# A change to a kernel

A Trainium2 kernel in raw Bass. Each change is traced through the code before it is run; then its result is given, and at the end why.

## The inputs

From the reference program:

~~~python
D_MODEL = 1024
BATCH = 1
SEQ = 2048
DEPTH = 1
DEC_BATCH = 8
DEC_SEQ = 1
PAST_LEN = 16384
PAGE_SIZE = 128
D_A = D_MODEL // 2
D_B = D_MODEL // 2
D_MIX = D_A + D_B
N_POOL = 4
POOL_WINDOWS = (2, 4, 8, 16)
POOL_GC = D_A // N_POOL
POOL_BUF = max(POOL_WINDOWS) - 1
HEAD_DIM = 128
N_HEADS_B = D_B // HEAD_DIM
D_QKV = 3 * D_B
CONV_K = 4
GDN_CHUNK = 64
D_IN = 2 * D_A + D_QKV + D_B + 2 * N_HEADS_B
EPS = 1e-6
kernel_name = 'hybrid_pool_gdn_decoder_step'
_drawn_inputs = setup_inputs
def setup_inputs(seed: int = 0) -> dict:
    key = jax.random.key(seed)
    ks = jax.random.split(key, 20)
    def nrm(k, shape, s):
        return jax.random.normal(k, shape, jnp.float32) * s
    dt = jnp.exp(jax.random.uniform(ks[16], (DEPTH, N_HEADS_B), jnp.float32, math.log(1e-3), math.log(1e-1)))
    return {
        'x_prompt': nrm(ks[0], (BATCH, SEQ, D_MODEL), 1.0),
        'x_sample': nrm(ks[1], (DEC_BATCH, DEC_SEQ, D_MODEL), 1.0),
        'c_prompt': nrm(ks[2], (BATCH, D_MODEL), 1.0),
        'c_sample': nrm(ks[3], (DEC_BATCH, D_MODEL), 1.0),
        'state_pool': nrm(ks[4], (DEPTH, DEC_BATCH, POOL_BUF, D_A), 1.0),
        'state_conv': nrm(ks[5], (DEPTH, DEC_BATCH, CONV_K - 1, D_QKV), 1.0),
        'state_ssm': nrm(ks[6], (DEPTH, DEC_BATCH, N_HEADS_B, HEAD_DIM, HEAD_DIM), 0.05),
        'w_ada': nrm(ks[7], (DEPTH, D_MODEL, 3 * D_MODEL), 0.1 * D_MODEL ** -0.5),
        'b_ada': nrm(ks[8], (DEPTH, 3 * D_MODEL), 0.01),
        'pre_norm_w': 1.0 + nrm(ks[9], (DEPTH, D_MODEL), 0.05),
        'post_norm_w': 1.0 + nrm(ks[10], (DEPTH, D_MODEL), 0.05),
        'w_in': nrm(ks[11], (DEPTH, D_MODEL, D_IN), D_MODEL ** -0.5),
        'conv_w': nrm(ks[12], (DEPTH, CONV_K, D_QKV), CONV_K ** -0.5),
        'pool_w': nrm(ks[13], (DEPTH, N_POOL, POOL_GC, POOL_GC), POOL_GC ** -0.5),
        'pool_scale': 1.0 + nrm(ks[14], (DEPTH, D_A), 0.05),
        'a_log': jnp.log(jax.random.uniform(ks[15], (DEPTH, N_HEADS_B), jnp.float32, 1.0, 16.0)),
        'dt_bias': dt + jnp.log(-jnp.expm1(-dt)),
        'o_norm_w': 1.0 + nrm(ks[17], (DEPTH, HEAD_DIM), 0.05),
        'w_out': nrm(ks[18], (DEPTH, D_MIX, D_MODEL), D_MIX ** -0.5),
    }
def setup_inputs(seed=0):
    import zlib
    import numpy as np
    out = dict(_drawn_inputs(seed))
    spreads = {}
    factors = {'post_norm_w': 8.0, 'pool_scale': 8.0, 'o_norm_w': 8.0}
    for name, (base, spread) in spreads.items():
        noise = np.random.default_rng([zlib.crc32(name.encode()), seed]).standard_normal(out[name].shape)
        drawn = base * np.exp(spread * noise) if base else spread * noise
        out[name] = __import__('jax').numpy.asarray(drawn.astype(out[name].dtype))
    for name, factor in factors.items():
        out[name] = (out[name] * factor).astype(out[name].dtype)
    return out
~~~

## The kernel

This version passes the check below. Parts that the changes do not touch are left out, as marked.

~~~python
from contextlib import ExitStack
import concourse.bass as bass
from concourse import mybir
F32 = mybir.dt.float32
F32R = mybir.dt.float32r
BF16 = mybir.dt.bfloat16
ALU = mybir.AluOpType
ACT = mybir.ActivationFunctionType
AX = mybir.AxisListType
P = 128
DM = 1024
KT = DM // P
SEQ = 2048
BT = 512
NB = SEQ // BT
C = 128
NC = BT // C
H = 4
NQ = 12
NG = 4
CK = 4
PB = 15
NS = 8
# ... lines 24 to 29 left out
NL = len(LEVELS)
# ... lines 31 to 40 left out
WS = 3
WR = 3
SUBS = 2 * (BS - 2) + 3
TILES = [("z", 0), ("z", 1), ("z", 2), ("z", 3), ("u", 0), ("u", 1), ("u", 2), ("z", 4), ("u", 3), ("z", 5), ("z", 6), ("z", 7)]
# ... lines 45 to 54 left out
    def __init__(self, sem, per, step=1, credit=None, at=0, turns=1):
        self.sem, self.per, self.step = sem, per, step
# ... lines 57 to 83 left out
def pool_after(n):
    if n >= PARTS or n % 8 != 6:
        return None
    kind, z = TILES[n // 8]
    return z - 4 if kind == "z" and z >= 4 else None
# ... lines 89 to 96 stand in the diff
        jobs.append(("sp", t))
        if t and t % 4 == 0:
            jobs.append(("sc", t // 4 - 1))
# ... lines 100 to 103 left out
        if t == GATES + 4:
            jobs.append(("gc", 0))
        if t >= SUMS and t - SUMS < 8:
# ... lines 107 to 112 stand in the diff
    jobs.append(("sb", 0))
    for slot, (c, p, sc, q, parts) in enumerate(PLAN):
# ... lines 115 to 141 left out
    for m in range(8):
        jobs.append(("xf", m))
        if m == 4:
            jobs.append(("so", 1))
        if m >= 2:
            jobs.append(("sp", OUT + m))
# ... lines 148 to 154 stand in the diff
        if kind == "sp":
            banks.append(None)
        elif kind in ("out", "so"):
# ... lines 158 to 162 left out
JOBS, JOB_BANK = psum_jobs()
JOB_AT = {job: n for n, job in enumerate(JOBS)}
# ... lines 165 to 179 left out
def sample_out_steps():
    out = []
    for m in range(9):
# ... lines 183 to 189 stand in the diff
    "act": ["x_sq", "g_tanh", "g_abs", "g_exp", "g_ln", "g_eg", "silu", "z_tanh", "y_sq"],
    "pool": ["rx0", "rx", "half", "rk", "rstd", "ry0", "ry"],
    "dve": (["xn", "h0", "h", "hh", "hl"] + [f"pj{t}" for t in range(4)] + ["g_a", "pj4", "pg0", "pj5"] + ["g_beta", "g_sp", "g_g"] + ["pj6", "pj7", "pj8", "pg1", "pj9", "pj10"]
            + ["g_d0", "g_d1", "pj11", "gvb"] + sample_plan_steps() + sample_out_steps() + ["ys1", "yn", "yr"]),
}
def layer_kernel(nc, a):
    ctx = ExitStack()
    with ctx:
        def sb(name, shape, dt=F32):
            return ctx.enter_context(nc.sbuf_tensor(name, shape, dt))
        def over(name, base, offset, shape, dt=F32):
            return nc.alloc_sbuf_tensor_at(name, shape, dt, offset=base + offset)
# ... lines 202 to 204 left out
        def event(name, per, step=1, credit=None):
            return Event(ctx.enter_context(nc.semaphore(name)), per, step, credit)
# ... lines 207 to 209 left out
        def sem(name):
            return ctx.enter_context(nc.semaphore(name))
        KB = 1024
# ... lines 213 to 230 left out
        rd = region("region_d", 32 * KB)
        hhi = over("hhi", rd, 0, [P, KT, BT], F32R)
# ... lines 233 to 235 left out
        htmp = over("htmp", rf, 0, [P, 2, BT])
# ... lines 237 to 245 left out
        tmpa = sb("tmpa", [P, 2, BT])
        raw = sb("raw", [P, RAW, BT + CK - 1])
        ubuf = sb("ubuf", [P, 2, BT + PB])
        win = sb("win", [P, 2, BT + PB])
        rp = region("region_p", 4 * KB)
        pooled = over("pooled", rp, 0, [P, 2, BT])
# ... lines 252 to 266 left out
        ident = sb("ident", [P, P])
        upper = sb("upper", [P, P])
        ones = sb("ones", [P, P])
        dmask = sb("dmask", [P, P])
        lmask = sb("lmask", [P, NL, P])
        gpw = sb("gpw", [P, DM])
        poolw = sb("poolw", [P, NG, P])
        wgr = sb("wgr", [P, KT, 8])
        wgh = sb("wgh", [P, KT, 8], F32R)
# ... lines 276 to 291 stand in the diff
        ga = sb("ga", [P, NC, H]); gab = sb("gab", [P, NC, H]); gl1 = sb("gl1", [P, NC, H])
# ... lines 293 to 300 left out
        hs = sb("hs", [P, KT, NS])
        g8, gdg, s8 = sb("g8", [NS, 8, H]), sb("gdg", [NS, NS, 2 * H]), sb("s8", [NS, 8])
        xrow = gpw[0:NS, :]
# ... lines 304 to 315 left out
        dl = over("dl", rg, 2688, [P, 4, H, NS])
# ... lines 317 to 326 stand in the diff
            return row.rearrange("p h (b i) -> p h b i", i=BS)
# ... lines 328 to 335 left out
        PREW, PSC, ONW, NEA, DTB = 0, 8, 12, 13, 17
        acc = [ctx.enter_context(nc.psum_tensor(f"acc{i}", [P, BT], F32)) for i in range(2)]
        ring = [ctx.enter_context(nc.psum_tensor(f"ring{i}", [P, BT], F32)) for i in range(BANKS)]
        def bank(kind, n=0):
            return ring[JOB_BANK[JOB_AT[kind, n]]]
# ... lines 341 to 344 left out
        def bc(col, n=C):
# ... lines 346 to 398 left out
        yr_f, ry_0 = event("yr_f", 4), event("ry_0", 1)
        xsq, rx_0, rx_f, xn = event("xsq", 4), event("rx_0", 1), event("rx_f", 1), event("xn", 4)
# ... lines 401 to 415 stand in the diff
        sample_sem = {who: sem("sample_" + who) for who in SAMPLE_STEPS}
        taken = dict.fromkeys(SAMPLE_STEPS, 0)
        def done(who, step):
            return sample_sem[who], SAMPLE_STEPS[who].index(step) + 1
        def step(who, name):
            assert SAMPLE_STEPS[who][taken[who]] == name, (who, name, SAMPLE_STEPS[who][taken[who]])
            taken[who] += 1
            return sample_sem[who], 1
        sample_reader = {"so": lambda n: done("dve", f"ys{n}"), "sp": lambda n: done("dve", f"pj{n}"), "sc": lambda n: done("dve", f"pg{n}"), "sg": lambda n: done("dve", "g_a"),
# ... lines 425 to 439 stand in the diff
            if pk == "out":
# ... lines 441 to 446 stand in the diff
            for ev, m in needs:
                if ev.sem not in latest or ev.rank(m) > latest[ev.sem][0]:
                    latest[ev.sem] = ev.rank(m), ev, m
            for _, ev, m in latest.values():
                eng.wait_ge(*ev(it, m))
        PROLOGUE, LAST = -1, NB - 1
        def tile_reader(eng, it, t):
# ... lines 454 to 458 left out
            else:
                kind, n = tile_kind(t)
                eng.wait_ge(*(z_f if kind == "z" else u_f)(it, n))
        spare = [b for n, b in enumerate(ring) if n not in {JOB_BANK[JOB_AT["xf", m]] for m in range(8)}]
        assert len(spare) == 3
        block = ctx.enter_context(nc.Block())
        @block.sync
# ... lines 466 to 489 stand in the diff
            def keep(t):
                sp.wait_ge(*split_done(t, 1))
                sp.dma_start(kept[t], slot_words(t)).then_inc(w_kept[t % WS], 16)
            def split_tile(t):
                for n in (2 * t, 2 * t + 1):
                    if n >= WR:
                        sp.wait_ge(*split_done(*divmod(n - WR, 2)))
# ... lines 497 to 513 left out
            def blocks_out(it):
                sp.wait_ge(*lt_f(it, NC - 1))
                for b in range(NBK):
# ... lines 517 to 522 stand in the diff
            def blocks_in(it):
# ... lines 524 to 526 left out
                for b in range(NBK):
                    for e in range(2):
# ... lines 529 to 537 stand in the diff
                    sp.dma_start(ssm[:], a["s_ssm"]).then_inc(sm_ssm, 16)
# ... lines 539 to 544 stand in the diff
                            for n in range(WS):
# ... lines 546 to 552 left out
                    if t == SUB_AT - (2 if it else 0):
# ... lines 554 to 559 stand in the diff
                    if r == 0:
# ... lines 561 to 565 left out
# ... lines 566 to 572 stand in the diff
# ... lines 573 to 587 left out
            sp.dma_start(a["ys"], ys[:]).then_inc(out_sem, 16)
# ... lines 589 to 600 left out
        def front_h(act, it, m):
            act.wait_ge(*job["xf"](it, m))
            if m >= 2 or it is not PROLOGUE:
                act.wait_ge(*h_lo(it, m - 2))
            nc.scalar.activation(htmp[:, m % 2], bank("xf", m)[:], ACT.Identity, bias=mod[:, m, 0:1],
                                 scale=amul[:, m, 0:1])
            if m == 0 and it is not PROLOGUE:
                act.wait_ge(*proj(it, OUT - 1))
            nc.scalar.activation(hhi[:, m], bank("xf", m)[:], ACT.Identity, bias=mod[:, m, 0:1],
                                 scale=amul[:, m, 0:1]).then_inc(h_hi.sem, 1)
        @block.scalar
        def _(act):
# ... lines 613 to 629 stand in the diff
                    act.wait_ge(raw_in[n % WR], 16 * (n // WR + 1))
                    if e == 0 and t >= WS:
                        act.wait_ge(*proj(0, t - WS))
# ... lines 633 to 640 stand in the diff
            def tile(it, t):
                act.wait_ge(*proj(it, t))
                if t < NQ:
                    act.wait_ge(*conv(it, t - RAW))
                    act.wait_ge(*hist_out(it, t - RAW))
                    nc.scalar.activation(raw[:, t % RAW, CK - 1:], acc[t % 2][:], ACT.Copy).then_inc(raw_f.sem, 1)
                else:
                    kind, n = tile_kind(t)
                    if kind == "z":
                        if n == 0:
                            act.wait_ge(*job["ss"](it, 7))
                            act.wait_ge(*job["ss"](it, 6))
                        act.wait_ge(*z_f(it, n - 2))
                        nc.scalar.activation(tmpa[:, n % 2], acc[t % 2][:], ACT.Tanh, scale=0.5).then_inc(tanh_f.sem, 1)
# ... lines 655 to 660 stand in the diff
# ... lines 661 to 663 left out
            def square_rows(it, hf, tiles):
                for t in tiles:
                    act.wait_ge(*(outp(it, 3 * hf + t) if t < 3 else proj(it, OUT + 4 * hf + 3)))
                    act.wait_ge(*ysq(it, 4 * hf + t - 1))
# ... lines 668 to 792 left out
        def front_xn(dve, it):
            dve.wait_ge(*rx_f(it, 0))
            for t in range(4):
                nc.vector.tensor_scalar(xb[:, t], xb[:, t], rx[:, t:t + 1], None, ALU.mult).then_inc(xn.sem, 1)
        def front_lo(dve, it, m):
            dve.wait_ge(*h_hi(it, m))
            nc.vector.tensor_tensor(hlo[:, m], htmp[:, m % 2], hhi[:, m].bitcast(F32), ALU.subtract).then_inc(h_lo.sem, 1)
        @block.vector
        def _(dve):
# ... lines 802 to 806 left out
# ... lines 807 to 841 stand in the diff
            dve.wait_ge(*done("dve", "h0"))
            nc.vector.tensor_tensor(hs[:], hs[:], mod[:, 0:8, 1:1 + NS], ALU.add).then_inc(*step("dve", "h"))
            dve.wait_ge(*done("dve", "h"))
# ... lines 845 to 864 stand in the diff
# ... lines 865 to 868 left out
                nc.vector.tensor_scalar(cacc[:, t % 2], r[:, 0:BT], cw[:, t, 0:1], None, ALU.mult).then_inc(conv_a.sem, 1)
# ... lines 870 to 958 left out
                nc.vector.tensor_copy(spt[:, g % WR, j * P:(j + 1) * P], bank("sp", t)[0:2 * NS, 0:P]).then_inc(*step("dve", f"pj{t}"))
# ... lines 960 to 978 left out
                def s(name):
                    return step("dve", name)
# ... lines 981 to 1074 left out
            def sample_out(it, m):
                def s(name):
                    return step("dve", name)
# ... lines 1078 to 1084 left out
                if m >= 1:
                    r = m - 1
                    nc.vector.tensor_tensor(ssm[:, r], ssm[:, r], gvb[:, r, 1].unsqueeze(2).to_broadcast([P, H, P]),
                                            ALU.mult).then_inc(*s(f"se{r}"))
# ... lines 1089 to 1100 stand in the diff
                    if t == GATES:
# ... lines 1102 to 1124 left out
                    if t == GATES + 4:
# ... lines 1126 to 1130 left out
                        dve.wait_ge(*g_ekg(it, -1))
# ... lines 1132 to 1137 stand in the diff
                        dve.wait_ge(*ss_ev(it, 3))
                        nc.vector.tensor_scalar(kk1[:], ssb[:, 0:4].rearrange("p h c -> p c h"), EPS, None, ALU.add).then_inc(k_1.sem, 1)
# ... lines 1140 to 1172 left out
                    nc.vector.tensor_copy(gvb[:].rearrange("p s a h -> p (s a h)"), bank("sb")[:, 0:64]).then_inc(*step("dve", "gvb"))
# ... lines 1174 to 1318 left out
                for t in range(4):
                    dve.wait_ge(*ytok_f(it, 4 + t))
                    nc.vector.scalar_tensor_tensor(out=ytok[:, t], in0=ytok[:, t], scalar=ry[:, t:t + 1], in1=xres[:, t],
                                                   op0=ALU.mult, op1=ALU.add).then_inc(yr_f.sem, 1)
            for it in range(NB):
                block_of(it, last=it == LAST)
            dve.wait_ge(*s_f(LAST, NC - 1))
            dve.wait_ge(*hist_out(LAST, NQ - 1))
            dve.wait_ge(*u_out(LAST, NG - 1))
# ... lines 1328 to 1333 stand in the diff
            nc.vector.tensor_tensor(ys[:], ys[:], xs[:], ALU.add).then_inc(*step("dve", "yr"))
# ... lines 1335 to 1345 left out
        def _(pool):
# ... lines 1347 to 1369 left out
            def u_tile(it, t):
                g = tile_kind(t)[1]
# ... lines 1372 to 1377 stand in the diff
                pool.wait_ge(*u_f(it, g))
                held(pool)
                nc.gpsimd.tensor_copy(uhist[:, g], u[:, BT:BT + PB]).then_inc(u_out.sem, 1)
                src, base = u, g * (g + 1) // 2
                for s in range(g + 1):
                    dst = win[:, (g + g - s) % 2]
# ... lines 1384 to 1392 left out
                    nc.gpsimd.tensor_tensor(dst[:, lo:], src[:, lo:], src[:, lo - (1 << s):BT + PB - (1 << s)],
                                            ALU.add).then_inc(u_add.sem, 1)
                    src = dst
                pool.wait_ge(*u_add(it, base + g))
# ... lines 1397 to 1403 stand in the diff
                    split_lo(it, t)
# ... lines 1405 to 1407 left out
                nc.gpsimd.tensor_scalar(sk0[:], ssb[:, 0:4].rearrange("p h c -> p c h"), EPS, None, ALU.add).then_inc(sk_0.sem, 1)
# ... lines 1409 to 1457 left out
        def front_pe(pe, it, m):
            bank_free(pe, it, "xf", m, (xn, 3))
            for t in range(4):
                last = nc.tensor.transpose(bank("xf", m)[:, t * P:(t + 1) * P], xb[:, t, m * P:(m + 1) * P], ident[:])
            last.then_inc(job["xf"].sem, 1)
        @block.tensor
# ... lines 1464 to 1512 stand in the diff
                for k in ks:
                    if k == 0:
                        if it:
                            pe.wait_ge(*weights_in(it, t))
                        tile_reader(pe, it, t)
                    if not it and k % (KT // 2) == 0:
                        pe.wait_ge(*split_done(t, 2 * k // KT))
                    if t == 0:
                        pe.wait_ge(*h_lo(it, k - 8))
                    nc.tensor.matmul(acc[t % 2][:], w[:, 0, k], hi[:, k], start=(k == 0), stop=False)
                    nc.tensor.matmul(acc[t % 2][:], w[:, 0, k], lo[:, k], start=False, stop=False)
                    last = nc.tensor.matmul(acc[t % 2][:], w[:, 1, k], hi[:, k], start=False, stop=(k == KT - 1))
                if ks[-1] == KT - 1:
                    last.then_inc(proj.sem, 1)
# ... lines 1527 to 1569 left out
                    nc.tensor.matmul(bank("sp", t)[0:2 * NS, 0:P], hs2[:, k], w[:, 0, k], start=(k == 0), stop=False)
                    last = nc.tensor.matmul(bank("sp", t)[0:NS, 0:P], hs2[:, k, 0:NS], w[:, 1, k], start=False, stop=(k == KT - 1))
# ... lines 1572 to 1628 left out
            def sample_state(it, m):
                bank_free(pe, it, "sop", m)
                pe.wait_ge(*done("dve", "krow"))
                for h in range(H):
# ... lines 1633 to 1650 stand in the diff
                            nc.tensor.matmul(bank("gates")[0:8, :], wgh[:, k], hhi[:, k], start=(k == 0), stop=False)
                            nc.tensor.matmul(bank("gates")[0:8, :], wgh[:, k], hlo[:, k], start=False, stop=False)
# ... lines 1653 to 1672 left out
                    if last and t == 2:
                        bank_free(pe, it, "sg")
# ... lines 1675 to 1680 stand in the diff
                        s = slice(c * C, (c + 1) * C)
# ... lines 1682 to 1688 left out
                    nc.tensor.matmul(bank("sb")[:, 0:64], ones[0:NS, :], gdg[:].rearrange("p s e -> p (s e)"), start=True,
                                     stop=True).then_inc(*step("pe", "sb0"))
# ... lines 1691 to 1752 left out
                for m in range(8):
# ... lines 1754 to 1757 left out
                    if m >= 2:
# ... lines 1759 to 1766 stand in the diff
# ... lines 1767 to 1782 left out
    ftab = (2 << np.arange(NG))[:, None] / cnt
    return {
        "x": x,
# ... lines 1786 to 1792 stand in the diff
        "post_w": f("post_norm_w"),
        "conv_w": perm(f("conv_w")[0]).reshape(CK, NQ, P).transpose(2, 1, 0),
# ... lines 1795 to 1838 left out
~~~

## The check

Each version is built for the chip and then run in the instruction-level simulator with its race detector on. The run must end, and the outputs must be finite and agree with the reference within bounds. A version can fail by a data race, a semaphore race, a deadlock, NaN or inf, wrong values, a read of memory that it has not written, or a refusal by the build. The simulator fills memory that was never written with NaN and refuses most reads of bytes that still belong to an earlier tile. The race detector takes semaphore waits and drains, with what follows from them, as order. Queue order serves between TensorE's matmuls and transposes, except in the row-tile case below; on another engine it does not order a compute instruction's write after an earlier compute instruction's read, whatever the distance. It also counts as data races, when nothing orders them, two engines on one PSUM bank and 32-partition quadrant, reads included; two matmuls from different row tiles of one tiling mode into one bank and quadrant; and two Pool instructions in which different Q7 cores both read or both write the same 16 partitions, the cores being counted from each operand's start partition. A wait on an engine's compute instruction covers its earlier compute instructions. Most reads of SBUF or PSUM bytes last written under another tensor's name are refused, padding included.

## Change 1, to the kernel above

~~~diff
--- before.py
+++ after.py
@@ -89,8 +89,11 @@
 SAMPLE_SLOT = {"conv": 1, "square": 2, "sums": 4, "root": 5, "delta": 6, "rows": 8, "mean": 8, "joined": 29, "gate": 30, "pool": 30,
                "pooled": 31, "mixed": 32}
 SAMPLE_JOBS = ("sp", "sc", "so", "sg", "sb", "s2", "kv", "dt", "son", "spl", "sgt", "sop")
-def absent(kind, last):
-    return kind == "xf" if last else kind in SAMPLE_JOBS
+FIRST_JOBS = ("ada", "grow")
+ADA_AT = {3: 0, 7: 1}
+GROW_AT = {5: 0, 9: 1}
+def absent(kind, it):
+    return (kind in FIRST_JOBS and it != 0) or (kind == "xf" if it == NB - 1 else kind in SAMPLE_JOBS)
 def psum_jobs():
     jobs = []
     for t in range(NQ):
@@ -107,6 +110,8 @@
             jobs.append(("ss", t - SUMS))
         if t == 2:
             jobs.append(("sg", 0))
+        jobs += [("ada", ADA_AT[t])] if t in ADA_AT else []
+        jobs += [("grow", GROW_AT[t])] if t in GROW_AT else []
         jobs += [("gb", c) for c in GB_AT.get(t, ())]
         jobs += [("kk", c) for c in KK_AT.get(t, ())]
         jobs += [("qk", c) for c in QK_AT.get(t, ())]
@@ -148,7 +153,6 @@
         if m == 4:
             jobs += [("out", 2), ("out", 3)]
         jobs.append(("sop", m))
-    jobs += [("sgt", 0), ("sgt", 1)]
     banks = [n % BANKS for n in range(early)]
     turn = 0
     for kind, n in jobs[early:]:
@@ -183,7 +187,6 @@
         out += ["krow"] if m == 0 else []
         out += ["ys0"] if m == 4 else []
         out += [f"se{m - 1}", f"sn{m - 1}"] if m else []
-        out += ["gr0", "gr1"] if m == 8 else []
     return out
 SAMPLE_STEPS = {
     "pe": ["hs"] + [f"{kind}{n}" for kind, n in JOBS if kind in SAMPLE_JOBS and kind != "so"],
@@ -276,16 +279,15 @@
         wgl = sb("wgl", [P, KT, 8], F32R)
         cw = sb("cw", [P, NQ, CK])
         vec = sb("vec", [P, 64])
-        bada = sb("bada", [P, 24])
+        bada = sb("bada", [P, 16])
         ftab = sb("ftab", [P, NG, 16])
         cin = sb("cin", [P, KT, 1 + NS])
-        mod = sb("mod", [P, 24, 1 + NS])
+        mod = sb("mod", [P, 16, 1 + NS])
         amul = sb("amul", [P, KT, 1 + NS])
         wada = [over(f"wada{j}", base, off, [P, KT, BT]) for j, (base, off) in enumerate(
             ((rd, 0), (rd, 16 * KB), (ra, 0), (ra, 16 * KB), (rc, 0), (rb, 0)))]
-        rows9 = [t[0:1 + NS, j] for t in (tmpa, htmp, pooled) for j in range(2)]
-        grow = ubuf[0:1].rearrange("p a b -> p (a b)")[:, 0:DM]
-        pwr = win[0:1].rearrange("p a b -> p (a b)")[:, 0:DM]
+        grow = ubuf[0:1 + NS].rearrange("p a b -> p (a b)")[:, 0:DM]
+        pwr = win[0:1 + NS].rearrange("p a b -> p (a b)")[:, 0:DM]
         ssx = sb("ssx", [P, 4]); rx0 = sb("rx0", [P, 4]); rx = sb("rx", [P, 4])
         ssy = sb("ssy", [P, 4, 2]); ry0 = sb("ry0", [P, 4]); ry = sb("ry", [P, 4])
         half = sb("half", [P, 16]); mhalf = sb("mhalf", [P, 16])
@@ -317,10 +319,11 @@
         spw = over("spw", rg, 3200, [P, NS * H])
         drow = over("drow", rh, 0, [NS * H, 2, P])
         krow = over("krow", rd, 0, [NS * H, NS * H, P])
-        xs, pw8, gr8, ys = (over(n, rd, (16 + 4 * j) * KB, [NS, DM]) for j, n in enumerate(("xs", "pw8", "gr8", "ys")))
+        xs, gr8, ys = (over(n, rd, (16 + 4 * j) * KB, [NS, DM]) for j, n in enumerate(("xs", "gr8", "ys")))
         kept = nc.dram_tensor("kept_w", (NW, P, 2 * DM), F32, kind="Internal").ap()
         ltd = nc.dram_tensor("lt_blocks", (NBK, NC * H, BS, BS), F32, kind="Internal").ap()
         xtd = nc.dram_tensor("inverse_blocks", (NBK, NC * H, 2, BS, BS), F32, kind="Internal").ap()
+        gate_rows = nc.dram_tensor("gate_rows", (NS, DM), F32, kind="Internal").ap()
         def md(c):
             return mtb[:, c] if c < 2 else mt2[:, c - 2]
         def diagonal(row):
@@ -401,15 +404,19 @@
         h_hi, h_lo = event("h_hi", 8), event("h_lo", 8)
         per_job = {"gates": 1, "gt": 1, "gc": 1, "ss": 8, "pool": 4, "w": NC * NL, "xx": NC * (NL - 1), "yy": NC * NL,
                    "out": 4, "xf": 8}
-        job = {kind: event("job_" + kind, per_job.get(kind, NC)) for kind in dict.fromkeys(k for k, _ in JOBS)}
+        job = {kind: event("job_" + kind, per_job.get(kind, NC)) for kind in dict.fromkeys(k for k, _ in JOBS)
+               if kind not in FIRST_JOBS}
         reader = {"gates": [g_c], "gt": [g_y, g_t], "gc": [gc_f], "ss": [ss_ev], "pool": [ya_f], "kt": [kt_f], "vt": [rv_f],
                   "gb": [d_1], "kk": [lt_f], "qk": [mt_f], "w": [w_f], "xx": [x_l], "yy": [y_l],
                   "ks": [ks_t], "qs": [ao_f], "u": [u_c], "su": [s_f], "mv": [o_f], "ot": [yb_f],
                   "out": [ytok_f], "xf": [h_hi]}
         s_const, s_prm, s_prm2, s_pre, s_end = (sem(n) for n in ("s_const", "s_prm", "s_prm2", "s_pre", "s_end"))
-        s_cact, s_mod, s_modc, s_rows, s_tr, s_trc, s_row, s_rowc = (sem(n) for n in (
-            "s_cact", "s_mod", "s_modc", "s_rows", "s_tr", "s_trc", "s_row", "s_rowc"))
-        ada_in = [sem(f"ada_in{i}") for i in range(6)]
+        s_cact, s_mod, s_modc, s_trc, s_row, s_rowc = (sem(n) for n in (
+            "s_cact", "s_mod", "s_modc", "s_trc", "s_row", "s_rowc"))
+        s_cin, s_ident, s_half, s_htmp, s_gate, gate_out = (sem(n) for n in (
+            "s_cin", "s_ident", "s_half", "s_htmp", "s_gate", "gate_out"))
+        ada_in = [[sem(f"ada_in{i}_{e}") for e in range(2)] for i in range(4)]
+        gate_in = [sem(f"gate_in{i}") for i in range(2)]
         out_sem = sem("out_sem")
         pool_held, pe_held = sem("pool_held"), sem("pe_held")
         sm_x0, sm_x, sm_st, sm_ssm = (sem(n) for n in ("sm_x0", "sm_x", "sm_st", "sm_ssm"))
@@ -425,15 +432,16 @@
                          "sb": lambda n: done("dve", "gvb"), "s2": lambda n: done("dve", "sst1"),
                          "kv": lambda n: done("dve", "d1"), "dt": lambda n: done("dve", "drow"),
                          "son": lambda n: done("dve", "ms0"), "spl": lambda n: done("dve", "yma"),
-                         "sgt": lambda n: done("dve", f"gr{n}"), "sop": lambda n: done("dve", f"sn{n}")}
+                         "sop": lambda n: done("dve", f"sn{n}")}
+        first_reader = {"ada": lambda n: (s_trc, 2 * n + 1), "grow": lambda n: (s_rowc, n + 1)}
         def bank_free(eng, it, kind, n=0, *needs):
             before, late = JOB_AT[kind, n], False
-            last = it is LAST
+            of = it
             while True:
                 before -= 1
                 if before < 0:
-                    before, late, last = len(JOBS) - 1, True, False
-                if JOB_BANK[before] == JOB_BANK[JOB_AT[kind, n]] and not absent(JOBS[before][0], last):
+                    before, late, of = len(JOBS) - 1, True, it - 1
+                if JOB_BANK[before] == JOB_BANK[JOB_AT[kind, n]] and not absent(JOBS[before][0], of):
                     break
             needs = list(needs)
             pk, pn = JOBS[before]
@@ -441,6 +449,8 @@
                 pn = 4 * (pn // 2) + 2 + pn % 2
             if pk in SAMPLE_JOBS:
                 eng.wait_ge(*sample_reader[pk](pn))
+            elif pk in FIRST_JOBS:
+                eng.wait_ge(*first_reader[pk](pn))
             elif not (late and it is PROLOGUE):
                 needs += [(ev, pn - ev.per if late else pn) for ev in reader[pk]]
             latest = {}
@@ -466,24 +476,20 @@
         def _(sp):
             for ev in (xres_in, y_out):
                 sp.nop().then_inc(ev.sem, ev.per * ev.step)
-            for dst, src in ((ident, a["ident"]), (upper, a["upper"]), (dmask, a["dmask"]), (lmask, a["lmask"])):
-                sp.dma_start(dst[:], src).then_inc(s_const, 16)
-            for dst, src in ((cin, a["c_all"]), (bada, a["b_ada"]), (vec[:, PREW:PREW + 8], a["pre_w"])):
+            def modulation(j):
+                for e in range(2):
+                    cols = slice(e * BT // 2, (e + 1) * BT // 2)
+                    sp.dma_start(wada[j][:, :, cols], a["w_ada"][j][:, :, cols]).then_inc(ada_in[j][e], 16)
+            sp.dma_start(cin[:], a["c_all"]).then_inc(s_cin, 16)
+            modulation(0)
+            modulation(1)
+            for dst, src in ((bada, a["b_ada"][:, 0:16]), (vec[:, PREW:PREW + 8], a["pre_w"])):
                 sp.dma_start(dst[:], src).then_inc(s_prm, 16)
-            sp.dma_start(wada[0][:], a["w_ada"][0]).then_inc(ada_in[0], 16)
+            sp.dma_start(ident[:], a["ident"]).then_inc(s_ident, 16)
             for i in range(4):
                 sp.dma_start(xb[:, i], a["x"][0][:, i]).then_inc(x_in.sem, 16)
+            modulation(2)
             sp.dma_start(xrow, a["xs"]).then_inc(sm_x0, 16)
-            for j in range(1, 4):
-                sp.dma_start(wada[j][:], a["w_ada"][j]).then_inc(ada_in[j], 16)
-            for dst, src in ((vec[:, PSC:PSC + 4], a["pool_scale"]), (vec[:, ONW:ONW + 1], a["o_norm"]),
-                             (vec[:, NEA:NEA + 4], a["a_log"].to_broadcast([P, H])),
-                             (vec[:, DTB:DTB + 4], a["dt_bias"].to_broadcast([P, H])),
-                             (cw, a["conv_w"]), (poolw, a["pool_w"]), (wgr, a["w_gate"]), (ftab, a["ftab"]),
-                             (pwr, a["post_w"]), (grow, a["b_gate"])):
-                sp.dma_start(dst[:], src).then_inc(s_prm2, 16)
-            for j in range(4, 6):
-                sp.dma_start(wada[j][:], a["w_ada"][j]).then_inc(ada_in[j], 16)
             def raw_half(n):
                 t, e = divmod(n, 2)
                 sp.dma_start(wraw[:, n % WR], a["w"][t][:, e * (KT // 2):(e + 1) * (KT // 2)]).then_inc(raw_in[n % WR], 16)
@@ -517,6 +523,9 @@
                     rows = slice(b * BS, (b + 1) * BS)
                     sp.dma_start(ltd[b].rearrange("n m i -> m n i"), lt[rows, :, :, rows].rearrange("p c h i -> p (c h) i")
                                  ).then_inc(lt_out, 16)
+                if it == 0:
+                    sp.wait_ge(s_trc, 4)
+                    sp.dma_start(gate_rows, grow[1:1 + NS]).then_inc(gate_out, 16)
                 sp.wait_ge(lt_out, 16 * NBK * (it + 1))
                 sp.wait_ge(*job["pool"](it, -1))
                 sp.dma_start(lb[:], ltd.rearrange("b n m i -> (b n) m i")).then_inc(lb_in, 16)
@@ -529,9 +538,22 @@
                         sp.dma_start(yx[b * BS:(b + 1) * BS, e], xtd[b][:, e].rearrange("n j i -> j n i")).then_inc(yx_in, 16)
             for n in range(WR):
                 raw_half(n)
+            modulation(3)
+            for dst, src in ((upper, a["upper"]), (dmask, a["dmask"]), (lmask, a["lmask"])):
+                sp.dma_start(dst[:], src).then_inc(s_const, 16)
+            for dst, src in ((vec[:, PSC:PSC + 4], a["pool_scale"]), (vec[:, ONW:ONW + 1], a["o_norm"]),
+                             (vec[:, NEA:NEA + 4], a["a_log"].to_broadcast([P, H])),
+                             (vec[:, DTB:DTB + 4], a["dt_bias"].to_broadcast([P, H])),
+                             (cw, a["conv_w"]), (poolw, a["pool_w"]), (wgr, a["w_gate"]), (ftab, a["ftab"]),
+                             (pwr, a["post_w"].to_broadcast([1 + NS, DM])), (grow, a["b_gate"].to_broadcast([1 + NS, DM]))):
+                sp.dma_start(dst[:], src).then_inc(s_prm2, 16)
+            def gate_quarter(n):
+                j, e = divmod(n, 4)
+                cols = slice(e * P, (e + 1) * P)
+                sp.dma_start(wada[4 + j][:, :, cols], a["w_ada"][4 + j][:, :, cols]).then_inc(gate_in[j], 16)
             def block_of(it, last=False):
-                sp.wait_ge(*job["xf"](it, -1))
                 if last:
+                    sp.wait_ge(*job["xf"](it, -1))
                     sp.wait_ge(*h_lo(it, -1))
                     for dst, src in ((cbuf, a["s_conv"]), (pbuf, a["s_pool"])):
                         sp.dma_start(dst[:], src).then_inc(sm_st, 16)
@@ -539,6 +561,8 @@
                 for t in range(NW):
                     if it == 0:
                         split_tile(t)
+                        if t < 8:
+                            gate_quarter(t)
                         if t == NW - 1:
                             keep(NW - 2)
                             keep(NW - 1)
@@ -554,6 +578,8 @@
                         blocks_out(it)
                     if t == SUB_AT + (1 if it else 3):
                         blocks_in(it)
+                    if t == 4 and not last:
+                        sp.wait_ge(*job["xf"](it, -1))
                     if 4 <= t < 8 and not last:
                         sp.dma_start(xb[:, t - 4], a["x"][it + 1][:, t - 4]).then_inc(x_in.sem, 16)
                     r = t - OUT - (1 if it else 4)
@@ -566,7 +592,8 @@
                 if last:
                     sp.wait_ge(*proj(LAST, OUT - 1))
                     sp.dma_start(xs[:], a["xs"]).then_inc(sm_x, 16)
-                    sp.dma_start(pw8[:], a["post_w"].to_broadcast([NS, DM])).then_inc(sm_x, 16)
+                    sp.wait_ge(gate_out, 16)
+                    sp.dma_start(gr8[:], gate_rows).then_inc(sm_x, 16)
             for it in range(NB):
                 block_of(it, last=it == LAST)
             y_rows(LAST)
@@ -613,17 +640,12 @@
             for ev in (raw_f, silu, sq, g_ab, g_e, g_l, g_t, g_eg, g_ekg, tanh_f, u_f, kt_f, d_e,
                        u_c, o_sq4, yhi_f, ysq):
                 act.nop().then_inc(ev.sem, ev.per)
-            act.wait_ge(s_prm, 48)
+            act.wait_ge(s_cin, 16)
             nc.scalar.activation(cin[:], cin[:], ACT.Silu).then_inc(s_cact, 1)
             front_act(act, PROLOGUE)
             act.wait_ge(sm_x0, 16)
             act.wait_ge(*xsq(PROLOGUE, 3))
             nc.scalar.activation(junk[0:NS, :], xrow, ACT.Square, accum_out=s8[:, 0:1]).then_inc(*step("act", "x_sq"))
-            act.wait_ge(s_prm2, 160)
-            nc.scalar.activation(vec[:, NEA:NEA + 4], vec[:, NEA:NEA + 4], ACT.Exp).then_inc(s_cact, 1)
-            act.wait_ge(s_pre, 5)
-            for m in range(8):
-                front_h(act, PROLOGUE, m)
             def halves_hi(t):
                 for e in range(2):
                     n = 2 * t + e
@@ -633,8 +655,19 @@
                         act.wait_ge(*kept_done(t - WS))
                     nc.scalar.activation(wsl[:, t % WS, 0, e * (KT // 2):(e + 1) * (KT // 2)], wraw[:, n % WR], ACT.Copy
                                          ).then_inc(w_hi, 1)
-            for t in range(WS - 1):
-                halves_hi(t)
+            def first_h(m):
+                act.wait_ge(*job["xf"](PROLOGUE, m))
+                if m >= 2:
+                    act.wait_ge(*h_lo(PROLOGUE, m - 2))
+                nc.scalar.activation(htmp[:, m % 2], bank("xf", m)[:], ACT.Identity, bias=mod[:, m, 0:1],
+                                     scale=amul[:, m, 0:1]).then_inc(s_htmp, 1)
+            for hf in range(2):
+                halves_hi(hf)
+                act.wait_ge(s_half, 3 * (hf + 1))
+                for m in range(4 * hf, 4 * hf + 4):
+                    first_h(m)
+            act.wait_ge(s_prm2, 160)
+            nc.scalar.activation(vec[:, NEA:NEA + 4], vec[:, NEA:NEA + 4], ACT.Exp).then_inc(s_cact, 1)
             def split_hi(it, t):
                 if it == 0 and t + WS - 1 < NW:
                     halves_hi(t + WS - 1)
@@ -655,6 +688,8 @@
                     else:
                         act.wait_ge(*pooled_f(it, n - 2))
                         act.wait_ge(*u_out(it, n - 2))
+                        if it == 0 and n == 0:
+                            act.wait_ge(gate_out, 16)
                         nc.scalar.activation(ubuf[:, n % 2, PB:], acc[t % 2][:], ACT.Copy).then_inc(u_f.sem, 1)
             def split_cols(cols):
                 nc.scalar.activation(yhi[:, 4:8, cols], y32[:, 4:8, cols], ACT.Copy).then_inc(yhi_f.sem, 1)
@@ -807,35 +842,33 @@
             nc.vector.memset(ones[:], 1.0)
             nc.vector.memset(hist[:], 0.0)
             nc.vector.memset(uhist[:], 0.0).then_inc(s_pre, 1)
-            for j in range(4):
-                dve.wait_ge(s_mod, j + 1)
-                nc.vector.tensor_copy(rows9[j], acc[j % 2][0:1 + NS, :]).then_inc(s_rows, 1)
-                if j == 1:
-                    front_xn(dve, PROLOGUE)
-                    dve.wait_ge(*done("pool", "rx"))
-                    nc.vector.tensor_scalar(xrow, xrow, s8[:, 2:3], None, ALU.mult).then_inc(*step("dve", "xn"))
-            dve.wait_ge(s_tr, 1)
-            dve.wait_ge(s_prm, 48)
-            nc.vector.tensor_tensor(mod[:, 0:16], spare[0][:, 0:144].rearrange("p (m s) -> p m s", m=16),
-                                    bada[:, 0:16].unsqueeze(2).to_broadcast([P, 16, 1 + NS]), ALU.add).then_inc(s_pre, 1)
+            front_xn(dve, PROLOGUE)
+            dve.wait_ge(s_prm, 32)
+            for hf in range(2):
+                ms = slice(4 * hf, 4 * hf + 4)
+                for e in range(2):
+                    dve.wait_ge(s_mod, 2 * hf + 2)
+                    of = slice(8 * e + 4 * hf, 8 * e + 4 * hf + 4)
+                    col = 36 * e
+                    nc.vector.tensor_tensor(mod[:, of], spare[hf][:, col:col + 36].rearrange("p (m s) -> p m s", m=4),
+                                            bada[:, of].unsqueeze(2).to_broadcast([P, 4, 1 + NS]), ALU.add).then_inc(s_half, 1)
+                dve.wait_ge(s_half, 3 * hf + 2)
+                nc.vector.scalar_tensor_tensor(out=amul[:, ms], in0=mod[:, 8 + 4 * hf:12 + 4 * hf], scalar=1.0,
+                                               in1=vec[:, PREW + 4 * hf:PREW + 4 * hf + 4].unsqueeze(2).to_broadcast([P, 4, 1 + NS]),
+                                               op0=ALU.add, op1=ALU.mult).then_inc(s_half, 1)
+                for m in range(4 * hf, 4 * hf + 4):
+                    dve.wait_ge(s_htmp, m + 1)
+                    nc.vector.tensor_copy(hhi[:, m], htmp[:, m % 2]).then_inc(h_hi.sem, 1)
+                    front_lo(dve, PROLOGUE, m)
+            dve.wait_ge(*done("pool", "rx"))
+            nc.vector.tensor_scalar(xrow, xrow, s8[:, 2:3], None, ALU.mult).then_inc(*step("dve", "xn"))
+            dve.wait_ge(s_prm2, 160)
+            nc.vector.tensor_copy(wgh[:], wgr[:]).then_inc(s_pre, 1)
             dve.wait_ge(s_pre, 2)
-            nc.vector.tensor_scalar(amul[:], mod[:, 8:16], 1.0, None, ALU.add).then_inc(s_pre, 1)
-            dve.wait_ge(s_pre, 3)
-            nc.vector.tensor_tensor(amul[:], amul[:], vec[:, PREW:PREW + 8].unsqueeze(2).to_broadcast([P, 8, 1 + NS]),
-                                    ALU.mult).then_inc(s_pre, 1)
+            nc.vector.tensor_tensor(wgl[:], wgr[:], wgh[:].bitcast(F32), ALU.subtract).then_inc(s_pre, 1)
             dve.wait_ge(s_cact, 2)
-            dve.wait_ge(s_prm2, 160)
             nc.vector.tensor_scalar(vec[:, NEA:NEA + 4], vec[:, NEA:NEA + 4], -1.0, None, ALU.mult)
             nc.vector.tensor_scalar(vec[:, PSC:PSC + 5], vec[:, PSC:PSC + 5], 0.5, None, ALU.mult)
-            nc.vector.tensor_copy(wgh[:], wgr[:]).then_inc(s_pre, 1)
-            dve.wait_ge(s_pre, 5)
-            nc.vector.tensor_tensor(wgl[:], wgr[:], wgh[:].bitcast(F32), ALU.subtract).then_inc(s_pre, 1)
-            for m in range(8):
-                front_lo(dve, PROLOGUE, m)
-                if m in (4, 7):
-                    j = 4 if m == 4 else 5
-                    dve.wait_ge(s_mod, j + 1)
-                    nc.vector.tensor_copy(rows9[j], acc[j % 2][0:1 + NS, :]).then_inc(s_rows, 1)
             dve.wait_ge(*done("pe", "hs"))
             nc.vector.tensor_tensor(hs[:], spare[2][:, 0:64].rearrange("p (k s) -> p k s", k=KT), amul[:, :, 1:1 + NS],
                                     ALU.mult).then_inc(*step("dve", "h0"))
@@ -845,20 +878,18 @@
             nc.vector.tensor_copy(hs2[:, :, 0:NS], hs[:]).then_inc(*step("dve", "hh"))
             dve.wait_ge(*done("dve", "hh"))
             nc.vector.tensor_tensor(hs2[:, :, NS:], hs[:], hs2[:, :, 0:NS].bitcast(F32), ALU.subtract).then_inc(*step("dve", "hl"))
-            dve.wait_ge(s_const, 64)
+            dve.wait_ge(s_const, 48)
+            dve.wait_ge(s_ident, 16)
             nc.vector.tensor_tensor(pair[:], ident[0:2 * NS, 0:NS], ident[0:2 * NS, NS:2 * NS], ALU.add).then_inc(s_pre, 1)
-            for m in range(2):
+            def gate_row(m):
                 cols = slice(m * BT, (m + 1) * BT)
-                dve.wait_ge(s_rows, 5 + m)
-                nc.vector.tensor_tensor(grow[:, cols], grow[:, cols], rows9[4 + m][0:1], ALU.add).then_inc(s_trc, 1)
+                dve.wait_ge(s_gate, m + 1)
+                nc.vector.tensor_tensor(grow[:, cols], grow[:, cols], bank("ada", m)[0:1 + NS, :], ALU.add).then_inc(s_trc, 1)
                 dve.wait_ge(s_trc, 2 * m + 1)
                 nc.vector.tensor_tensor(grow[:, cols], grow[:, cols], pwr[:, cols], ALU.mult).then_inc(s_trc, 1)
-            dve.wait_ge(s_tr, 2)
-            nc.vector.tensor_tensor(mod[:, 16:24], spare[1][:, 0:72].rearrange("p (m s) -> p m s", m=8),
-                                    bada[:, 16:24].unsqueeze(2).to_broadcast([P, 8, 1 + NS]), ALU.add)
-            for m in range(2):
+            def gate_copy(m):
                 dve.wait_ge(s_row, m + 1)
-                nc.vector.tensor_copy(gpw[:, m * 512:(m + 1) * 512], (spare[2], spare[0])[m][:]).then_inc(s_rowc, 1)
+                nc.vector.tensor_copy(gpw[:, m * BT:(m + 1) * BT], bank("grow", m)[:]).then_inc(s_rowc, 1)
             def convolve(it, t):
                 r = raw[:, t % RAW]
                 dve.wait_ge(*hist_out(it, t - RAW))
@@ -1089,12 +1120,6 @@
                     dve.wait_ge(*done("pe", f"sop{r}"))
                     dve.wait_ge(*done("dve", f"se{r}"))
                     nc.vector.tensor_tensor(ssm[:, r], ssm[:, r], heads(bank("sop", r)), ALU.add).then_inc(*s(f"sn{r}"))
-                if m == 8:
-                    dve.wait_ge(sm_x, 32)
-                    for e in range(2):
-                        dve.wait_ge(*done("pe", f"sgt{e}"))
-                        nc.vector.tensor_tensor(gr8[:, e * 512:(e + 1) * 512], bank("sgt", e)[0:NS, :],
-                                                pw8[:, e * 512:(e + 1) * 512], ALU.mult).then_inc(*s(f"gr{e}"))
             def block_of(it, last=False):
                 for t in range(NQ):
                     convolve(it, t)
@@ -1132,6 +1157,10 @@
                         nc.vector.tensor_tensor(gd[:], gcs[:, 1], gcs[:, 0], ALU.subtract).then_inc(g_d.sem, 1)
                     if SUMS <= t < SUMS + 8:
                         stat(it, t - SUMS)
+                    if it == 0 and t in ADA_AT:
+                        gate_row(ADA_AT[t])
+                    if it == 0 and t in GROW_AT:
+                        gate_copy(GROW_AT[t])
                     for c in GB_AT.get(t, ()):
                         decay(it, c)
                     if t == SUMS + 3:
@@ -1328,6 +1357,7 @@
             dve.nop().then_inc(s_end, 1)
             sample_half(LAST, 1)
             dve.wait_ge(*done("pool", "ry"))
+            dve.wait_ge(sm_x, 32)
             nc.vector.scalar_tensor_tensor(out=ys[:], in0=ys[:], scalar=s8[:, 6:7], in1=gr8[:], op0=ALU.mult,
                                            op1=ALU.mult).then_inc(*step("dve", "yn"))
             dve.wait_ge(*done("dve", "yn"))
@@ -1372,6 +1402,8 @@
                 u = ubuf[:, g % 2]
                 pool.wait_ge(*pooled_f(it, g - 2))
                 pool.wait_ge(*u_out(it, g - 2))
+                if it == 0 and g == 0:
+                    pool.wait_ge(gate_out, 16)
                 held(pool)
                 nc.gpsimd.tensor_copy(u[:, 0:PB], uhist[:, g]).then_inc(u_in.sem, 1)
                 pool.wait_ge(*u_in(it, g))
@@ -1397,7 +1429,7 @@
                 pool.wait_ge(*ftab_f(it, -1))
                 nc.gpsimd.tensor_tensor(src[:, PB:PB + 16], src[:, PB:PB + 16], ftab[:, g], ALU.mult).then_inc(win_f.sem, 1)
             pool.wait_ge(s_prm2, 160)
-            pool.wait_ge(s_const, 64)
+            pool.wait_ge(s_const, 48)
             pool.wait_ge(s_pre, 1)
             def block_of(it, last=False):
                 for t in range(NQ):
@@ -1464,49 +1496,51 @@
         def _(pe):
             for ev in [proj, outp] + [e for k, e in job.items() if k != "xf"]:
                 pe.nop().then_inc(ev.sem, ev.per)
-            pe.wait_ge(s_const, 64)
+            def modulate(j, e):
+                pe.wait_ge(ada_in[j][e], 16)
+                for i in range(2 * e, 2 * e + 2):
+                    for k in range(KT):
+                        last = nc.tensor.matmul(spare[j // 2][:, 36 * (j % 2) + 9 * i:36 * (j % 2) + 9 * i + 9], wada[j][:, k, i * P:(i + 1) * P],
+                                                cin[:, k, :], start=(k == 0), stop=(k == KT - 1))
+                if e:
+                    last.then_inc(s_mod, 1)
+            pe.wait_ge(s_cact, 1)
+            for j in range(3):
+                modulate(j, 0)
+                modulate(j, 1)
+            pe.wait_ge(s_ident, 16)
+            for m in range(3):
+                front_pe(pe, PROLOGUE, m)
+            modulate(3, 0)
+            front_pe(pe, PROLOGUE, 3)
+            modulate(3, 1)
+            for m in range(4, 7):
+                front_pe(pe, PROLOGUE, m)
             pe.wait_ge(s_pre, 1)
-            pe.wait_ge(s_cact, 1)
-            def turn_rows(j, dst, col):
-                pe.wait_ge(s_rows, j + 1)
-                for i in range(4):
-                    last = nc.tensor.transpose(dst[:, col + 9 * i:col + 9 * (i + 1)], rows9[j][:, i * P:(i + 1) * P],
-                                               ident[0:1 + NS, 0:1 + NS])
-                return last
-            for j in range(6):
-                pe.wait_ge(ada_in[j], 16)
-                if j >= 2:
-                    pe.wait_ge(s_rows, j - 1)
+            def gate_rows_of(j):
+                pe.wait_ge(gate_in[j], 64)
+                bank_free(pe, 0, "ada", j)
                 for k in range(KT):
-                    last = nc.tensor.matmul(acc[j % 2][0:1 + NS, :], cin[:, k, :], wada[j][:, k], start=(k == 0),
+                    last = nc.tensor.matmul(bank("ada", j)[0:1 + NS, :], cin[:, k, :], wada[4 + j][:, k], start=(k == 0),
                                             stop=(k == KT - 1))
-                last.then_inc(s_mod, 1)
-                if 1 <= j <= 3:
-                    turn_rows(j - 1, spare[0], (j - 1) * 36)
-                if j == 2:
-                    for m in range(3):
-                        front_pe(pe, PROLOGUE, m)
-                if j == 3:
-                    turn_rows(3, spare[0], 108).then_inc(s_tr, 1)
-                    pe.wait_ge(*done("dve", "xn"))
-                    for k in range(KT):
-                        last = nc.tensor.transpose(spare[2][:, k * NS:(k + 1) * NS], xrow[:, k * P:(k + 1) * P], ident[0:NS, 0:NS])
-                    last.then_inc(*step("pe", "hs"))
-                    for m in range(3, 5):
-                        front_pe(pe, PROLOGUE, m)
-                if j == 4:
-                    for m in range(5, 8):
-                        front_pe(pe, PROLOGUE, m)
-            turn_rows(4, spare[1], 0)
-            turn_rows(5, spare[1], 36).then_inc(s_tr, 1)
-            pe.wait_ge(s_pre, 2)
-            pe.wait_ge(*done("dve", "h"))
-            for m in range(2):
+                last.then_inc(s_gate, 1)
+            def gate_rows_spread(m):
+                bank_free(pe, 0, "grow", m)
                 pe.wait_ge(s_trc, 2 * m + 2)
-                nc.tensor.matmul((spare[2], spare[0])[m][:], ones[0:1, :], grow[0:1, m * 512:(m + 1) * 512], start=True,
+                nc.tensor.matmul(bank("grow", m)[:], ones[0:1, :], grow[0:1, m * BT:(m + 1) * BT], start=True,
                                  stop=True).then_inc(s_row, 1)
-            pe.wait_ge(s_rowc, 2)
-            pe.wait_ge(*done("dve", "hl"))
+            def first_tile():
+                for k in range(4):
+                    tile(0, 0, k)
+                front_pe(pe, PROLOGUE, 7)
+                for k in range(4, KT):
+                    tile(0, 0, k)
+                pe.wait_ge(*done("dve", "xn"))
+                for k in range(KT):
+                    last = nc.tensor.transpose(spare[2][:, k * NS:(k + 1) * NS], xrow[:, k * P:(k + 1) * P], ident[0:NS, 0:NS])
+                last.then_inc(*step("pe", "hs"))
+                pe.wait_ge(s_pre, 4)
+                pe.wait_ge(s_const, 48)
             def tile(it, t, part=None):
                 hi, lo, w = hhi, hlo, wsl[:, slot(it, t)]
                 ks = range(KT) if part is None else range(part, part + 1)
@@ -1633,18 +1667,16 @@
                     last = nc.tensor.matmul(bank("sop", m)[:, h * P:(h + 1) * P], krow[:, m * H + h], drow[:, 1], start=True,
                                             stop=True)
                 last.then_inc(*step("pe", f"sop{m}"))
-            def sample_rows(it, kind, what):
-                for m in range(8):
-                    if m % 4 == 0:
-                        bank_free(pe, it, kind, m // 4)
-                    last = nc.tensor.transpose(bank(kind, m // 4)[0:NS, (m % 4) * P:(m % 4 + 1) * P], what(m), ident[:])
-                    if m % 4 == 3:
-                        last.then_inc(*step("pe", f"{kind}{m // 4}"))
             def block_of(it, last=False):
                 for t in range(NQ):
                     if last:
+                        if t == 0:
+                            pe.wait_ge(*done("dve", "hl"))
                         sample_tile(it, t)
-                    tile(it, t)
+                    if it == 0 and t == 0:
+                        first_tile()
+                    else:
+                        tile(it, t)
                     if t == GATES:
                         bank_free(pe, it, "gates")
                         for k in range(KT):
@@ -1675,6 +1707,10 @@
                         for k in range(KT):
                             mm = nc.tensor.matmul(bank("sg")[0:NS, 0:8], hs[:, k], wgr[:, k], start=(k == 0), stop=(k == KT - 1))
                         mm.then_inc(*step("pe", "sg0"))
+                    if it == 0 and t in ADA_AT:
+                        gate_rows_of(ADA_AT[t])
+                    if it == 0 and t in GROW_AT:
+                        gate_rows_spread(GROW_AT[t])
                     for c in GB_AT.get(t, ()):
                         four(it, "gb", c, lambda h: gg[:, c, h:h + 1].to_broadcast([P, C]), lambda h: upper[:], (g_g, 0))
                     for c in KK_AT.get(t, ()):
@@ -1759,8 +1795,6 @@
                         out_tile(it, m)
                     if last:
                         sample_state(it, m)
-                if last:
-                    sample_rows(it, "sgt", lambda e: mod[:, 16 + e, 1:1 + NS])
             for it in range(NB):
                 block_of(it, last=it == LAST)
 def layouts(i):
@@ -1786,7 +1820,7 @@
         "c_all": np.concatenate([f("c_prompt"), f("c_sample")]).T.reshape(KT, P, 1 + NS).transpose(1, 0, 2),
         "w": np.concatenate([tiles(np.concatenate([k, q, v, zb, za, u], 1))[order], w_out]),
         "w_gate": w_in[:, 3072:].reshape(KT, P, 8).transpose(1, 0, 2),
-        "w_ada": f("w_ada")[0].reshape(KT, P, 6, BT).transpose(2, 1, 0, 3),
+        "w_ada": f("w_ada")[0].reshape(KT, P, 6, BT).transpose(2, 1, 0, 3)[[0, 2, 1, 3, 4, 5]],
         "b_ada": f("b_ada")[0].reshape(24, P).T,
         "b_gate": f("b_ada")[:, 2 * DM:],
         "pre_w": f("pre_norm_w")[0].reshape(KT, P).T,
~~~

### Trace

1. Hunks in order.
- Job list: `absent` takes the block number; `ada` and `grow` become jobs at t=3,7 and t=5,9; `sgt` goes.
- DVE steps lose `gr0`, `gr1`.
- `bada` and `mod` shrink to 16; `grow` and `pwr` become 9-row views of `ubuf` and `win`; `rows9` goes.
- `pw8` goes, so `gr8` and `ys` shift; DRAM `gate_rows` is added.
- Semaphores are regrouped; `bank_free` gains `first_reader`.
- SP: modulation weights load in halves, gate weights in quarters during block 0; the xf wait moves to t=4.
- ACT: `first_h` writes only `htmp`. DVE: copies `hhi`, builds mod and amul by halves, handles gate rows.
- ACT and Pool wait for `gate_out` at u tile 0. PE: `modulate`, `first_tile`.
- `w_ada` is permuted `[0, 2, 1, 3, 4, 5]`.

2. Job list and `bank_free`. For it=0, `of = it`, so `ada` is present; for it=1 to 3 it is absent. On wrap `of = it - 1`. In PROLOGUE `it != 0` makes both absent, as wanted. `ada n` is released at `s_trc` 2n+1: add 0 gives 1, multiply 0 gives 2, add 1 gives 3. The bank is read only by the add, so 1 and 3 are right. `grow n` is released at `s_rowc` n+1. PE calls `sg`, then ada, grow, `gb`, as in the list. `job` skips FIRST_JOBS, and the PE nop loop runs over `job`, so nothing missing is named.

3. Modulation values. After the permutation, j=0 is shift columns 0–511, j=1 scale 0–511, j=2 shift upper, j=3 scale upper. `spare[j // 2]` at `36 * (j % 2) + 9 * i` puts half 0 in `spare[0]`, shift at 0–35 and scale at 36–71. DVE reads `col = 36 * e` into `8 * e + 4 * hf`: 0–3 and 8–11, then 4–7 and 12–15. All match. Stationary [128,128] by moving [128,9] gives [128,9]. Each `start` clears the bank's written bits, not data, as the Trainium skill's PSUM page says; groups finish one by one, so earlier columns survive.

4. Could DVE read `spare[0]` while PE writes it? `s_mod` rises at e=1 of each j. DVE waits for 2 (j=0,1 finished) and then 4. PE's next writes go to `spare[1]` or xf banks. No shared bank remains, and `spare[2]` takes only the hs transposes.

5. `s_half`: mod writes give 1 and 2, amul waits for 2 and makes 3; second half 4, 5, wait 5, then 6. ACT waits for 3 and 6. Later h0 reads amul on DVE; DVE had waited for `s_htmp` 5 and above, which ACT raised only after `s_half` 6.

6. `hhi` lies on `wada[0]` (rd offset 0). DVE writes `hhi[:, 0]` after `s_mod` 2, when all reads of j=0,1 are complete. Each `hhi[:, k]` is written before PE's `h_lo(it, k-8)` permits its read, so no old-name bytes are read. `htmp[:, m % 2]` is reused only after `h_lo(PROLOGUE, m - 2)`, which follows both DVE reads. `h_hi` is raised by DVE for 1–8, and by ACT for block 0 after `proj(0, OUT-1)`, so the increments are ordered.

7. Prologue cycle? PE does transposes 0–2, `modulate(3, 0)`, transpose 3 (needs h_hi 0), then 4–6, which need h_hi 1–3. Those need ACT `halves_hi(0)` with raw halves 0 and 1, loaded without a wait, and `s_half` 3. ACT's `halves_hi(1)` needs raw half 3; SP issues it at t=1 after `split_done(0, 0)`. Pool's printed preconditions are `s_prm2` 160, `s_const` 48 and `s_pre` 1, all DMAs issued by SP before block 0 or an early memset. Transpose 7 sits after k=0..3, whose h_lo values come from the first half. Then h_lo 4–7, `xn`, hs, DVE h0..hl, pair; PE waits for `s_pre` 4. The count is memset 1, wgh 2, wgl 3, pair 4. No cycle appears.

8. PE lost `done("dve","h")` and `"hl"` before block 0. `s_pre` 4 is raised by the pair op, after h0 and hl on DVE, and a wait covers earlier instructions. `spare[2]` is therefore read before reuse; `spare[0]` and `spare[1]` earlier still, through `h_lo` 7. In the last block `hl` is awaited explicitly.

9. Gate weights. Quarters 0–3 raise `gate_in[0]` to 64, quarters 4–7 `gate_in[1]`. PE at t=3 needs SP at t=3, which needs `split_done(2, 0)`; PE has already needed tile 3's split, so this is reachable. SP's new wait at t=4 is for xf 7 of the prologue, inside tile 0. The residents of `rc` and `rb` are in left-out lines; whether anything uses them before t=7 cannot be shown.

10. Gate rows. `grow` has 1054 flattened columns, of which 1024 are used. `cin` stationary M=9 gives [9,512] in one bank; the add takes one PSUM input. `s_prm2` totals ten DMAs, 160. Row 0 is spread by a K=1 matmul after `s_trc` 2 or 4.

11. Can the u tile overwrite `grow` early? ACT and Pool wait for `gate_out`, which follows `s_trc` 4. DVE reached that after `gate_copy(0)`, so PE's m=0 read is done. PE's m=1 read at t=9 touches flat 527–541, which Pool writes at u tile 1. Pool had waited for `u_f(0, 0)`, behind `proj(0, 16)`; PE's t=9 matmul is earlier. ACT's copies follow proj too. `win` is written only after `u_f`, and its gate_row reads precede `s_trc` 4.

12. `gate_out` itself: SP issues it in `blocks_out(0)` at t == SUB_AT, after `lt_f(0, NC-1)`. Might Pool's wait at u tile 0 (t=16) block what SP needs? SP at SUB_AT needs split of tile SUB_AT-1, so this would close a cycle for SUB_AT well past 16, or if KK_AT is that late. SUB_AT and KK_AT are left out, so this stays unproven.

13. `xrow` is in `gpw`; `gate_copy(0)` follows `s_row`, behind PE's hs transposes. Later readers of `gpw` come after many waits on PE, which takes `s_rowc` on bank reuse.

14. The end. `gr8` (rd 20 KiB) loads from `gate_rows` after `gate_out` 16; `sm_x` 32 counts xs and gr8, awaited before `yn`. Rows 1–8 hold (ada + bias) × post weight, the old product. `ys` ends at 28 KiB of 32. Step lists match with gr and sgt removed.

15. Forecast: no printed line shows a fault. The riskiest access is the u-tile write over `grow`, closed by `pool.wait_ge(gate_out, 16)` with `s_trc` 4. What remains open is the region overlap (a race) and SUB_AT (a deadlock), both unseen. A pass is the likelier result.

Verdict before the run: it passes the check (chance of passing: 74 in 100).

### Result

The version passed the check. It also gave the right result on a Trainium2 chip.

## Why change 1 passed

A near version failed with a data race:

~~~text
PsumBankConflict: PSUM bank conflict (core 0): DVE READ(ring0) and the earlier PE WRITE(ring0) both use PSUM bank 2, partitions 0-31, and nothing orders them: the earlier instruction is PE instruction #58 and engine DVE is only synchronized with PE instructions through #32.
Prior Instruction I-6133 :  PE Matmult out=[dt.float32@ring0_set+63:[[512, 128], [1, 9]]] in=[dt.float32@cin_set+9:[[72, 128], [1, 9]], dt.float32@wada1_78_set+896:[[4096, 128], [1, 128]]] start_tensor_calc=False stop_tensor_calc=False tile_size=(128, 128) tile_position=(0, 0) 
[cut]
~~~

From that version to this one:

~~~diff
--- before.py
+++ after.py
@@ -848,8 +848,8 @@
                 ms = slice(4 * hf, 4 * hf + 4)
                 for e in range(2):
-                    dve.wait_ge(s_mod, 2 * hf + e + 1)
+                    dve.wait_ge(s_mod, 2 * hf + 2)
                     of = slice(8 * e + 4 * hf, 8 * e + 4 * hf + 4)
-                    col = 36 * (2 * hf + e)
-                    nc.vector.tensor_tensor(mod[:, of], spare[0][:, col:col + 36].rearrange("p (m s) -> p m s", m=4),
+                    col = 36 * e
+                    nc.vector.tensor_tensor(mod[:, of], spare[hf][:, col:col + 36].rearrange("p (m s) -> p m s", m=4),
                                             bada[:, of].unsqueeze(2).to_broadcast([P, 4, 1 + NS]), ALU.add).then_inc(s_half, 1)
                 dve.wait_ge(s_half, 3 * hf + 2)
@@ -1501,5 +1501,5 @@
                 for i in range(2 * e, 2 * e + 2):
                     for k in range(KT):
-                        last = nc.tensor.matmul(spare[0][:, 36 * j + 9 * i:36 * j + 9 * i + 9], wada[j][:, k, i * P:(i + 1) * P],
+                        last = nc.tensor.matmul(spare[j // 2][:, 36 * (j % 2) + 9 * i:36 * (j % 2) + 9 * i + 9], wada[j][:, k, i * P:(i + 1) * P],
                                                 cin[:, k, :], start=(k == 0), stop=(k == KT - 1))
                 if e:
~~~

The place most easily broken is the hand-over of the modulation results from PE to DVE through PSUM. Two lines keep it right. `spare[j // 2][:, 36 * (j % 2) + 9 * i:...]` puts j=0,1 in one bank and j=2,3 in another. `dve.wait_ge(s_mod, 2 * hf + 2)` lets DVE read a bank only after both of its j are complete. After `s_mod` 2, PE's following writes go to `spare[1]` and the xf banks; `spare` excludes the latter by construction.

The near version kept all four j in `spare[0]` and waited for `2 * hf + e + 1`, so the first read needed only `s_mod` 1. Its message fits exactly. j=0 is 4 × 8 = 32 matmuls, and DVE was "only synchronized with PE instructions through #32". The conflicting write at `ring0_set+63` is 36 + 27: j=1, i=3. With `cin_set+9` (k=1) it is number 32 + 24 + 2 = 58. Different columns do not help: the message counts bank and partitions, and the Trainium skill's PSUM page says two engines on one bank and quadrant collide even at disjoint columns. Both changes are needed by the code: with one bank, waiting for 2 would still let j=2 write beside the read. The near version on the chip: not run.

The trace in hindsight. The forecast was right. Step 4 decided it: `s_mod` "rises at e=1 of each j", DVE waits for 2 and then 4, and no later prologue write shares the bank; step 8 adds the later reuse through `h_lo` 7 and `s_pre` 4. Step 15 ranked the u-tile write over `grow` as riskiest, whereas the near version broke at the bank step 4 had closed. Steps 9 and 12 rested on left-out lines (the residents of `rc` and `rb`, and `SUB_AT` with `KK_AT`). The pass settles for the check that neither the region overlap nor the `gate_out` wait fails. Step 13's "many waits" for later `gpw` readers was loose.

To carry over. When small matmul results are packed into one PSUM bank and evacuated piecewise, check that each evacuation waits for the last matmul into that bank and that the next matmuls go to another or wait for the evacuation, since disjoint columns do not separate two engines.
